# A change to a kernel

A Trainium2 kernel in Tile. Each change is traced through the code before it is run; then its result is given, and at the end why.

## The inputs

From the reference program:

~~~python
D_MODEL = 1024
BATCH = 1
SEQ = 1024
DEPTH = 1
D_FF = 2816
SSM_WIDTH = 512
SSM_GROUP = 16
SSM_GROUPS = SSM_WIDTH // SSM_GROUP
SSM_STATE = 64
DT_MIN = 1e-3
DT_MAX = 1e-1
ATT_HEADS = 8
ATT_HEAD_DIM = 64
ATT_WIDTH = ATT_HEADS * ATT_HEAD_DIM
GRID_W = 64
WIN_H = 8
WIN_W = 16
IN_COLS = SSM_WIDTH + 3 * ATT_WIDTH + 2 * D_MODEL
SPLITS = (SSM_WIDTH,
          SSM_WIDTH + ATT_WIDTH,
          SSM_WIDTH + 2 * ATT_WIDTH,
          SSM_WIDTH + 3 * ATT_WIDTH,
          SSM_WIDTH + 3 * ATT_WIDTH + D_MODEL)
EPS = 1e-6
NEG_INF = -1e30
kernel_name = "hybrid_s5_natten_macaron_encoder"
~~~

The reference program's inputs, by name, type and shape:

~~~text
x: float32 [1, 1024, 1024]
ffn1_norm: float32 [1, 1024]
ffn1_w_gate: float32 [1, 1024, 2816]
ffn1_w_up: float32 [1, 1024, 2816]
ffn1_w_down: float32 [1, 2816, 1024]
mix_norm: float32 [1, 1024]
w_in: float32 [1, 1024, 4096]
ssm_a_re_fwd: float32 [1, 32, 64]
ssm_a_im_fwd: float32 [1, 32, 64]
ssm_log_dt_fwd: float32 [1, 32]
ssm_b_re_fwd: float32 [1, 32, 64, 16]
ssm_b_im_fwd: float32 [1, 32, 64, 16]
ssm_c_re_fwd: float32 [1, 32, 16, 64]
ssm_c_im_fwd: float32 [1, 32, 16, 64]
ssm_a_re_bwd: float32 [1, 32, 64]
ssm_a_im_bwd: float32 [1, 32, 64]
ssm_log_dt_bwd: float32 [1, 32]
ssm_b_re_bwd: float32 [1, 32, 64, 16]
ssm_b_im_bwd: float32 [1, 32, 64, 16]
ssm_c_re_bwd: float32 [1, 32, 16, 64]
ssm_c_im_bwd: float32 [1, 32, 16, 64]
ssm_d: float32 [1, 512]
ssm_w_glu: float32 [1, 512, 512]
ssm_b_glu: float32 [1, 512]
att_rpb: float32 [1, 8, 15, 31]
w_branch_ssm: float32 [1, 512, 1024]
w_branch_att: float32 [1, 512, 1024]
w_out: float32 [1, 1024, 1024]
ffn2_norm: float32 [1, 1024]
ffn2_w_gate: float32 [1, 1024, 2816]
ffn2_w_up: float32 [1, 1024, 2816]
ffn2_w_down: float32 [1, 2816, 1024]
final_norm: float32 [1024]
~~~

## The kernel

This version passes the check below. Parts that the changes do not touch are left out, as marked.

~~~python
import itertools
import math
import concourse.bass as bass
import concourse.tile as tile
from concourse import mybir
F32 = mybir.dt.float32
F32R = mybir.dt.float32r
I32 = mybir.dt.int32
AF = mybir.ActivationFunctionType
ALU = mybir.AluOpType
PSUM = bass.MemoryType.PSUM
DRAM = bass.MemoryType.DRAM
P = 128
KD = 8
NT = 1024
HALF = 512
NF = 22
BLOCKS = [1, 3, 3, 3, 3, 3, 3, 3]
EPS = 1e-6
BIG = 1e30
G1, GM, G2, GF, DS, BG = 0, 8, 16, 24, 32, 36
NVEC = 40
NG = 32
NB = 16
RL = 240
PACE = 6
LAG = 4
FILL = (24, 3, 3)
FETCH = 36
GELU = (12, 8)
LEAD = (40,110)
def hs(half):
    return slice(half * HALF, half * HALF + HALF)
class Weights:
    def __init__(self, nc, pool):
        self.nc, self.pool = nc, pool
        self.units, self.loaded, self.split, self.at = [], 0, 0, 0
        self.raw, self.parts = {}, {}
    def plan(self, src):
        self.units.append(src)
    def load(self, upto):
        while self.loaded < min(upto, len(self.units)):
            src = self.units[self.loaded]
            n = src.shape[1]
            raw = self.pool.tile([P, 1024], F32, tag="wr", name="wr", bufs=3)
            self.nc.sync.dma_start(out=raw[:, :n], in_=src)
            self.raw[self.loaded] = (raw, n)
            self.loaded += 1
    def _split(self, upto):
        nc = self.nc
        while self.split < min(upto, len(self.units)):
            self.load(self.split + 1)
            raw, n = self.raw.pop(self.split)
            hi = self.pool.tile([P, 1024], F32R, tag="wh", name="wh", bufs=4)
            lo = self.pool.tile([P, 1024], F32R, tag="wl", name="wl", bufs=4)
            nc.scalar.copy(hi[:, :n], raw[:, :n])
            nc.vector.tensor_tensor(out=lo[:, :n], in0=raw[:, :n], in1=hi[:, :n].bitcast(F32), op=ALU.subtract)
            self.parts[self.split] = (hi, lo)
            self.split += 1
            self.load(self.split + 3)
    def next(self, ahead=2):
        self._split(self.at + 1 + ahead)
        got = self.parts.pop(self.at)
        self.at += 1
        return got
class Body:
    def __init__(self, nc, tc, a, out, dbg=None):
        self.nc, self.tc, self.a, self.out, self.dbg = nc, tc, a, out, dbg or {}
    def mm(self, out, lhsT, rhs, start=True, stop=True):
        self.nc.tensor.matmul(out, lhsT, rhs, start=start, stop=stop)
    def bank(self, name="ps"):
        return self.psum.tile([P, HALF], F32, tag="ps", name=name, bufs=8)
    def pair(self, dt, name, pool=None, tag="b"):
        pool = pool or self.big
        return [pool.tile([P, HALF], dt, tag=tag, name=f"{name}{i}") for i in (0, 1)]
    def square_add(self, st, h, eng=None):
        nc = self.nc
        if "acc" not in st:
            st["acc"] = self.const.tile([P, HALF], F32, tag="acc", name="acc", bufs=2)
            nc.scalar.activation(out=st["acc"], in_=h, func=AF.Square)
        else:
            sq = self.const.tile([P, HALF], F32, tag="sq", name="sq", bufs=2)
            nc.scalar.activation(out=sq, in_=h, func=AF.Square)
            (eng or nc.gpsimd).tensor_tensor(out=st["acc"], in0=st["acc"], in1=sq, op=ALU.add)
    def rsqrt(self, y, ps, t, m):
        nc = self.nc
        nc.scalar.activation(out=t, in_=ps, func=AF.Sqrt, bias=self.eps[:, 0:1])
        nc.vector.tensor_scalar(out=m, in0=ps, scalar1=EPS, scalar2=None, op0=ALU.add)
        nc.vector.reciprocal(y, t)
        nc.vector.tensor_tensor(out=t, in0=y, in1=y, op=ALU.mult)
        nc.vector.scalar_tensor_tensor(out=t, in0=t, scalar=-0.5, in1=m, op0=ALU.mult, op1=ALU.mult)
        nc.vector.scalar_tensor_tensor(out=y, in0=t, scalar=1.5, in1=y, op0=ALU.add, op1=ALU.mult)
    def rstd(self, st, half, then=None):
        nc = self.nc
        ps = self.bank()
        for t in range(4):
            self.mm(ps[:, 2 * t : 2 * t + 2], st["acc"][:, t * P : t * P + P], self.ones[:, 0:2])
        new = lambda n: self.const.tile([P, 8], F32, tag=n, name=n, bufs=2)
        y = self.rt[half] = new("rt")
        self.rsqrt(y, ps[:, 0:8], new("rtt"), new("rtm"))
        diag = self.const.tile([P, HALF], F32, tag="sq", name="diag", bufs=2)
# ... lines 102 to 106 left out
        def spread():
            ps = self.bank()
            self.mm(ps, self.ones, diag)
            self.rs[half] = self.const.tile([P, HALF], F32, tag="rs", name="rs", bufs=2)
            nc.scalar.copy(self.rs[half], ps)
            if then:
                then()
        self.defer(1, spread)
    def enter(self, h, k, half, gcol, u, pool, tag):
        nc = self.nc
        n = 16 if tag == "act" else None
        hi = pool.tile([P, HALF], F32R, tag=tag, name="uh", bufs=n)
        lo = pool.tile([P, HALF], F32R, tag=tag, name="ul", bufs=n)
        g = self.vecs[:, gcol + k : gcol + k + 1]
        nc.scalar.activation(out=hi, in_=h[k][half], func=AF.Copy, scale=g)
        nc.vector.scalar_tensor_tensor(
            out=lo, in0=h[k][half], scalar=g, in1=hi.bitcast(F32), op0=ALU.mult, op1=ALU.subtract
        )
        u[0][k][half], u[1][k][half] = hi, lo
    def new_u(self):
        return [[None, None] for _ in range(KD)], [[None, None] for _ in range(KD)]
    def defer(self, n, fn):
        self.later.append([n, fn])
    def poke(self):
        for item in list(self.later):
            item[0] -= 1
            if item[0] <= 0:
                self.later.remove(item)
                item[1]()
    def split(self, hi, lo, x):
        self.nc.scalar.copy(hi, x)
        self.nc.vector.tensor_tensor(out=lo, in0=x, in1=hi.bitcast(F32), op=ALU.subtract)
    def normed(self, h, gcol, u, place):
        sts = [{}, {}]
        def parts(d, half):
            self.enter(h, d, half, gcol, u, *place[half])
        def done(d, half):
            if half == 0 and d:
                parts(d - 1, 0)
            self.square_add(sts[half], h[d][half])
            if d == KD - 1:
                if half == 0:
                    parts(d, 0)
                else:
                    for k in range(KD):
                        parts(k, 1)
                self.defer(2, lambda: self.rstd(sts[half], half))
        done.sts = sts
        return done
    def passes(self, banks, w, cols, xh, xl, ks, halves=(0, 1), first=True, last=True):
        wh, wl = w
        n = len(ks)
        for part, xs in ((wh, (xh, xl)), (wl, (xh,))):
            for i, k in enumerate(ks):
                for j, x in enumerate(xs):
                    for half in halves:
                        st = first and part is wh and i == 0 and j == 0
                        sp = last and part is wl and i == n - 1
                        self.mm(banks[half], part[:, cols(i)], x[k][half], st, sp)
                        yield
    def run(self, gen):
        for _ in gen:
            pass
# ... lines 170 to 182 left out
    def ffn(self, h, uh, ul, done, side, fresh=False):
        nc, W = self.nc, self.W
        tile_f = {}
        col = lambda i: slice(i * P, i * P + P)
        def evac(f, gate, up, half):
            sg = self.tmp.tile([P, HALF], F32, tag="t1", name="sg", bufs=2)
            a = self.tmp.tile([P, HALF], F32, tag="t2", name="a", bufs=2)
            nc.vector.tensor_tensor(out=sg, in0=gate, in1=self.rs[half], op=ALU.mult)
            nc.scalar.activation(out=sg, in_=sg, func=AF.Silu)
            nc.vector.tensor_tensor(out=a, in0=up, in1=self.rs[half], op=ALU.mult)
            nc.vector.tensor_tensor(out=a, in0=a, in1=sg, op=ALU.mult)
            self.split(tile_f[f][0][half], tile_f[f][1][half], a)
        held, ended = [], []
        def settle():
            while held:
                evac(*held.pop(0))
        def gate_up(f):
            tile_f[f] = (self.pair(F32R, "ah"), self.pair(F32R, "al"))
            wg = W.next()
            wu = W.next() if f == 0 and fresh else None
            for halves in ((0,), (1,)) if f < 1 + fresh else ((0, 1),):
                g = {half: self.bank() for half in halves}
                u = None
                if wu and halves == (0,):
                    u = {0: self.bank()}
                    for k in range(KD):
                        for banks, w in ((g, wg), (u, wu)):
                            self.run(self.passes(banks, w, lambda i: col(k), uh, ul, [k], halves, k == 0, k == KD - 1))
                else:
                    self.run(self.passes(g, wg, col, uh, ul, range(KD), halves))
                self.poke()
                if f == 1 and halves == (1,):
                    settle()
                wu = wu or W.next()
                if not u:
                    u = {half: self.bank() for half in halves}
                    self.run(self.passes(u, wu, col, uh, ul, range(KD), halves))
                self.poke()
                held.extend((f, g[half], u[half], half) for half in halves)
            if f == 0 and not fresh:
                while self.later:
                    self.poke()
            if f or not fresh:
                settle()
            side()
        def down(f0, n, halves, final):
            xh = [tile_f[f0 + i][0] for i in range(n)]
            xl = [tile_f[f0 + i][1] for i in range(n)]
            for dp in range(4):
                w = W.next()
                while ended:
                    done(*ended.pop(0))
                for d in (0, 1):
                    banks = {half: self.bank() for half in halves}
                    c = lambda i: slice(i * 256 + d * P, i * 256 + d * P + P)
                    self.run(self.passes(banks, w, c, xh, xl, range(n), halves))
                    for half in halves:
                        t = h[2 * dp + d][half]
                        nc.vector.scalar_tensor_tensor(
                            out=t, in0=banks[half], scalar=0.5, in1=t, op0=ALU.mult, op1=ALU.add
                        )
                        if final:
                            ended.append((2 * dp + d, half))
                self.poke()
                side()
        f0, prev = 0, None
        for n in BLOCKS:
            for i in range(n):
                gate_up(f0 + i)
                if i == 0 and prev:
                    down(*prev, (0, 1), False)
            prev = (f0, n)
            f0 += n
        down(*prev, (0,), True)
        down(*prev, (1,), True)
        while ended:
            done(*ended.pop(0))
    def ssm_params(self, pool, keep):
        nc = self.nc
        raw = pool.tile([P, 3, NG], F32, name="sraw")
        nc.sync.dma_start(out=raw, in_=self.a["ssm_p"])
        are, aim, ldt = raw[:, 0, :], raw[:, 1, :], raw[:, 2, :]
        count = [0]
        def new():
            count[0] += 1
            return pool.tile([P, NG], F32, tag="sp", name=f"sp{count[0]}", bufs=14)
        def tt(x, y, op, out=None):
            out = new() if out is None else out
            nc.vector.tensor_tensor(out=out, in0=x, in1=y, op=op)
            return out
        def ts(x, s1, op0, s2=None, op1=None, out=None):
            out = new() if out is None else out
            if op1 is None:
                nc.vector.tensor_scalar(out=out, in0=x, scalar1=s1, scalar2=None, op0=op0)
            else:
                nc.vector.tensor_scalar(out=out, in0=x, scalar1=s1, scalar2=s2, op0=op0, op1=op1)
            return out
        def stt(x, s, y, op0, op1, out=None):
            out = new() if out is None else out
            nc.vector.scalar_tensor_tensor(out=out, in0=x, scalar=s, in1=y, op0=op0, op1=op1)
            return out
        MAGIC = 12582912.0
        def nearest(x, scale):
            n = ts(x, scale, ALU.mult, MAGIC, ALU.add)
            return ts(n, MAGIC, ALU.subtract, out=n)
        def exp(x):
# ... lines 289 to 300 left out
            e = pool.tile([P, NG], I32, tag="se", name="se", bufs=1)
# ... lines 302 to 343 left out
        L = pool.tile([P, 2, 9, NG], F32, name="lpow")
        def cmul(o, x, y, n):
            t = pool.tile([P, 4, NG], F32, tag="sc", name="sc", bufs=2)
            u = pool.tile([P, 4, NG], F32, tag="sc", name="sc", bufs=2)
            t, u = t[:, :n], u[:, :n]
            tt(x[0], y[0], ALU.mult, out=t)
            tt(x[1], y[1], ALU.mult, out=u)
            tt(t, u, ALU.subtract, out=o[0])
            tt(x[0], y[1], ALU.mult, out=t)
            tt(x[1], y[0], ALU.mult, out=u)
            tt(t, u, ALU.add, out=o[1])
        def lam(k, n=1):
            return (L[:, 0, k : k + n, :], L[:, 1, k : k + n, :])
        def wide(k, n):
            return tuple(x.to_broadcast([P, n, NG]) for x in lam(k))
# ... lines 359 to 371 left out
        self.f = keep.tile([P, 2, NG], F32, name="sf")
# ... lines 373 to 375 left out
        tt(ni, are, ALU.mult, out=u)
# ... lines 377 to 380 left out
        self.rho = keep.tile([P, NG], F32, name="rho")
# ... lines 382 to 384 left out
        self.rot = keep.tile([P, 7, 2, NG], F32, name="rot")
# ... lines 386 to 392 left out
        self.PW = keep.tile([P, 2, 8, NG], F32, name="pw")
        self.PO = keep.tile([P, 2, 8, NG], F32, name="po")
# ... lines 395 to 400 left out
    def ssm_k0(self, q):
        nc, pool = self.nc, self.ssm
        gs = slice(8 * q, 8 * q + 8)
        bc = pool.tile([P, 8, 64], F32, name="k0bc", bufs=1)
        nc.sync.dma_start(out=bc, in_=self.a["ssm_bc"][:, gs, :])
        yield
        bb = pool.tile([P, 4, P], F32, name="k0bb", bufs=1)
        t = pool.tile([P, P], F32, tag="lt", name="k0t", bufs=1)
# ... lines 409 to 415 left out
        ps = self.bank()[:, :P]
        self.mm(ps, bb[:, 0], bb[:, 2], True, False)
        self.mm(ps, bb[:, 1], bb[:, 3], False, True)
        o = pool.tile([P, P], F32, name="k0o", bufs=1)
# ... lines 420 to 426 left out
    def bbar(self, ore, oim, bc, gs, t, eng):
        n = bc.shape[1]
        fr = self.f[:, 0, gs].unsqueeze(2).to_broadcast([P, n, 16])
        fi = self.f[:, 1, gs].unsqueeze(2).to_broadcast([P, n, 16])
        br, bi = bc[:, :, 0:16], bc[:, :, 16:32]
        m = lambda o, x, y, op: eng.tensor_tensor(out=o, in0=x, in1=y, op=op)
        m(ore, br, fr, ALU.mult)
        m(t, bi, fi, ALU.mult)
        m(ore, ore, t, ALU.subtract)
        m(oim, bi, fr, ALU.mult)
        m(t, br, fi, ALU.mult)
        m(oim, oim, t, ALU.add)
    def load_bc(self, b):
        self.bc = self.ssm.tile([P, 2, 64], F32, tag="bc", name="bc", bufs=2)
        self.nc.sync.dma_start(out=self.bc, in_=self.a["ssm_bc"][:, 2 * b : 2 * b + 2, :])
    def ssm_prep(self, b):
# ... lines 443 to 447 left out
        pad = pool.tile([P, 2, 2, 2, 16], F32, tag="pad", name="pad", bufs=1)
        bb = pool.tile([P, 2, 2, 16], F32, tag="bb", name="bb", bufs=1)
        t = pool.tile([P, 2, 16], F32, tag="bt", name="bt", bufs=1)
# ... lines 451 to 456 left out
        nci = pool.tile([P, 2, 16], F32, tag="nci", name="nci", bufs=1)
# ... lines 458 to 461 left out
        le = pool.tile([P, 2, 2, 8, 16], F32, tag="le", name="le", bufs=1)
        lo = pool.tile([P, 2, 2, 8, 16], F32, tag="lo", name="lo", bufs=4)
# ... lines 464 to 468 left out
        ):
            t = pool.tile([P, 2, 8, 16], F32, tag=tag, name=tag, bufs=1)
# ... lines 471 to 478 left out
    def ssm_table(self, b):
        nc, pool, st = self.nc, self.ssm, self.ss[b]
        m = lambda o, x, y, op: nc.vector.tensor_tensor(out=o, in0=x, in1=y, op=op)
        if b % 2 == 0:
            tab = self.tab = pool.tile([P, 2, 4, P], F32, tag="tab", name="tab", bufs=1)
# ... lines 484 to 486 left out
            for i in range(7):
# ... lines 488 to 490 left out
                y = pool.tile([P, 2, 4, 64], F32, tag="tb", name="ty", bufs=1)[:, :, :, 0:n]
# ... lines 492 to 495 left out
                m(new[:, 1], new[:, 1], y[:, 0], ALU.add)
        st["tab"] = (self.tab, slice(2 * (b % 2), 2 * (b % 2) + 2))
    def ssm_operands(self, b):
        nc, pool, st = self.nc, self.ssm, self.ss[b]
        ps = self.bank()
        for c in (0, 1):
            for g in (0, 1):
                o = (2 * c + g) * P
                nc.tensor.transpose(ps[:, o : o + P], st["le"][:, c, g].rearrange("p s c -> p (s c)"), self.ident)
        let = pool.tile([P, 2, 2, P], F32, tag="let", name="let", bufs=2)
        nc.scalar.copy(let.rearrange("p a b c -> p (a b c)"), ps)
        st["let"] = let
        ps = self.bank()[0:32, 0 : 2 * P]
        for g in (0, 1):
            for c in (0, 1):
# ... lines 511 to 517 left out
        o = pool.tile([32, 2, P], F32, tag="ko", name="ko", bufs=1)
# ... lines 519 to 522 left out
    def ssm_loads(self, b):
        nc, pool, st = self.nc, self.ssm, self.ss[b]
        st["m"] = pool.tile([P, 2, P], F32, tag="mm", name="sm", bufs=3)
        st["u"] = pool.tile([P, 2, P], F32, tag="su", name="su", bufs=3)
        nc.sync.dma_start(out=st["u"], in_=self.zs[b])
        for g in (0, 1):
            src = bass.AP(
                tensor=self.rows.tensor, offset=self.rows.offset + (2 * b + g) * 16 * RL, ap=[[16, 8], [RL, 16], [1, P]]
            )
            nc.sync.dma_start(out=st["m"][:, g], in_=src)
    def ssm_enter(self, b):
        nc, pool, st = self.nc, self.ssm, self.ss[b]
        ps = self.bank().rearrange("p (c g j) -> p c g j", c=2, g=2)
        for c in (0, 1):
            for g in (0, 1):
                self.mm(ps[:, c, g], st["let"][:, c, g], st["u"][:, g])
        e = pool.tile([P, 2, 2, P], F32, tag="ev", name="ev", bufs=1)
        nc.scalar.copy(e[0:64], ps[0:64])
        nc.scalar.copy(e[64:128].rearrange("p c g j -> p (c g) j"), ps[64:128].rearrange("p c g j -> p (c g) j")[:, :, ::-1])
        st["e"] = e
    def rotate(self, x, st):
        nc, pool = self.nc, self.ssm
        tab, gs = st["tab"]
        c = tab[:, 0, gs, :].rearrange("p g j -> p (g j)")
        s = tab[:, 1, gs, :].rearrange("p g j -> p (g j)")
        ta = pool.tile([P, 2, 2 * P], F32, tag="ta", name="ta", bufs=1)
        tb = pool.tile([P, 2, 2 * P], F32, tag="tb", name="tb", bufs=1)
        xx = x.rearrange("p c g j -> p c (g j)")
        nc.vector.tensor_tensor(out=ta, in0=xx, in1=c.unsqueeze(1).to_broadcast([P, 2, 2 * P]), op=ALU.mult)
        nc.vector.tensor_tensor(out=tb, in0=xx, in1=s.unsqueeze(1).to_broadcast([P, 2, 2 * P]), op=ALU.mult)
        return ta, tb
    def ssm_scan(self, b):
        nc, pool, st = self.nc, self.ssm, self.ss[b]
        ta, tb = self.rotate(st["e"], st)
        yield
        w = pool.tile([P, 2, 2, P], F32, tag="ev", name="ww", bufs=1)
        f = lambda x: x.rearrange("p g j -> p (g j)")
# ... lines 560 to 567 left out
        ta, tb = self.rotate(w, st)
        yield
        s = self.sx
        f = lambda x: x.rearrange("p c (g j) -> p c g j", g=2)
# ... lines 572 to 579 left out
    def ssm_leave(self, b):
        nc, pool, st = self.nc, self.ssm, self.ss.pop(b)
        ps = self.bank()[:, 0 : 2 * P]
        for g in (0, 1):
            o = ps[:, g * P : g * P + P]
            self.mm(o, st["m"][:, g], st["u"][:, g], True, False)
            for c in (0, 1):
                self.mm(o, st["lo"][:, c, g].rearrange("p t c -> p (t c)"), st["s"][:, c, g], False, c == 1)
        y = pool.tile([P, 2, P], F32, tag="sy", name="sy", bufs=1)
        nc.scalar.copy(y.rearrange("p g j -> p (g j)"), ps)
# ... lines 590 to 592 left out
    def ssm_steps(self):
        self.sx = self.ssm.tile([P, 2, 2, P], F32, name="sx", bufs=1)
        self.nc.vector.memset(self.sx, 0.0)
        self.load_bc(0)
        k0 = [self.ssm_k0(q) for q in range(4)]
        next(k0[0])
        for n in range(NB + 4):
            if 0 <= n - 2 < NB:
                self.ssm_loads(n - 2)
            if 0 <= n - 3 < NB:
                self.ssm_enter(n - 3)
            yield
            scan = self.ssm_scan(n - 3) if 0 <= n - 3 < NB else iter(())
            next(scan, None)
            yield
            if 0 <= n - 4 < NB:
                self.ssm_leave(n - 4)
            yield
            next(scan, None)
            yield
            next(scan, None)
            if 0 <= n - 1 < NB:
                self.ssm_operands(n - 1)
            if n == 1 or (n % 4 == 0 and 0 < n < NB):
                next(k0[n // 4])
            yield
            if n < NB:
                self.ssm_prep(n)
            if n % 4 == 2 and n // 4 < 3:
                next(k0[n // 4 + 1])
            if n == 0 or (n % 4 == 3 and n // 4 < 3):
                next(k0[(n + 1) // 4])
            yield
            if 0 <= n - 2 < NB:
                self.ssm_table(n - 2)
            yield
    def plan_mix(self, W):
        a = self.a
# ... lines 631 to 634 left out
        for i in range(8):
            W.plan(a["w_v"][i % 4])
        for hp in range(4):
            W.plan(a["w_in"][4 + hp])
            W.plan(a["w_in"][8 + hp])
        for i in range(4):
            W.plan(a["w_glu"][i])
# ... lines 642 to 645 left out
    def ssm_inputs(self, u, pool, side):
        nc, W = self.nc, self.W
        col = lambda i: slice(i * P, i * P + P)
        view = lambda x: x.rearrange("p (c s r) -> p c s r", c=4, s=8)
        for c in range(4):
            w = W.next()
            z = pool.tile([P, NT], F32, tag="z", name="z", bufs=2)
            zv = z.rearrange("p (s r c) -> p c s r", s=8, r=16)
            waiting = []
            for halves in ((0,), (1,)) if c == 0 else ((0, 1),):
                banks = {half: self.bank() for half in halves}
                self.run(self.passes(banks, w, col, *u, range(KD), halves))
                self.poke()
                waiting += banks.items()
            while self.later:
                self.poke()
            for half, ps in waiting:
# ... lines 663 to 674 left out
    def gates(self, u):
        nc, W = self.nc, self.W
        for c in range(16):
            w = W.next()
            banks = [self.bank(), self.bank()]
            yield from self.passes(banks, w, lambda i: slice(i * P, i * P + P), *u, range(KD))
            for half in (0, 1):
                g = self.ssm.tile([P, HALF], F32, tag="g", name="g", bufs=2)
                nc.scalar.copy(g, banks[half])
                nc.sync.dma_start(out=self.gs[c, :, hs(half)], in_=g)
    def values(self, u, V):
        nc, W = self.nc, self.W
        for half in (0, 1):
            banks = [self.bank() for _ in range(4)]
            for q in range(4):
                wh, wl = W.next()
                for part, xs in ((wh, u), (wl, u[:1])):
                    for i in (0, 1):
                        k = 2 * q + i
                        for j, x in enumerate(xs):
                            for t in range(4):
                                self.mm(
                                    banks[t], x[k][half][:, t * P : t * P + P], part[:, i * HALF : i * HALF + HALF],
                                    k == 0 and j == 0 and part is wh, k == KD - 1 and part is wl,
                                )
                                yield
            for t in range(4):
                v = self.big.tile([P, HALF], F32, tag="b", name="V")
                nc.scalar.activation(out=v, in_=banks[t], func=AF.Copy, scale=self.rt[half][:, 2 * t : 2 * t + 1])
                V.append(v)
    def heads(self, u):
        nc, W = self.nc, self.W
        box = {}
        def queries_keys(hp, own, stage):
            got = []
            for which in (0, 1):
                w = W.next()
                banks = [self.bank(), self.bank()]
                if hp == 3 and which:
                    for k in range(KD):
                        yield from self.passes(
                            banks, w, lambda i: slice(k * P, k * P + P), *u, [k], (0, 1), k == 0, k == KD - 1
                        )
                else:
                    yield from self.passes(banks, w, lambda i: slice(i * P, i * P + P), *u, range(KD))
                place = (self.big, "b", None) if own else (self.mix, "qk", 8)
                hi, lo = ([place[0].tile([P, HALF], F32R, tag=place[1], name="qk", bufs=place[2]) for _ in (0, 1)] for _ in (0, 1))
                scale = 1.0 if which else -0.125
                for half in (0, 1):
                    t = stage.tile([P, HALF], F32, tag="st", name="qt", bufs=4)
                    nc.vector.tensor_tensor(out=t, in0=banks[half], in1=self.rs[half], op=ALU.mult)
                    nc.scalar.activation(out=hi[half], in_=t, func=AF.Copy, scale=scale)
                    nc.vector.scalar_tensor_tensor(
                        out=lo[half], in0=t, scalar=scale, in1=hi[half].bitcast(F32), op0=ALU.mult, op1=ALU.subtract
                    )
                got.append((hi, lo))
            box[hp] = got
        return queries_keys, box
    def attend(self, V, queries_keys, box, y, s, at):
        nc, pool = self.nc, self.mix
        def fill(n=0):
            for _ in range(n):
                if next(filler, "end") == "end":
                    return
        bm = self.bm
        def window(c):
            return max(c - 1, 0), min(c + 1, 7)
        def scores(h, c):
            (qh, ql), (kh, kl) = box[h // 2]
            e = h % 2
            r = slice(64 * e, 64 * e + 64)
            lo, hi = window(c)
            ps = self.bank()
            q = slice((c % 4) * P, (c % 4) * P + P)
            runs = []
            for half in (0, 1):
                a, b = max(lo, 4 * half), min(hi, 4 * half + 3)
                if a <= b:
                    runs.append((half, a, b))
            for half, a, b in runs:
                o = ps[:, (a - lo) * P : (b - lo + 1) * P]
                kk = slice((a - 4 * half) * P, (b - 4 * half + 1) * P)
                for i, (x, y) in enumerate(((qh, kh), (ql, kh), (qh, kl))):
                    self.mm(o, x[c // 4][r, q], y[half][r, kk], i == 0, i == 2)
            return ps
        def soften(h, c, ps):
            lo, hi = window(c)
            n = (hi - lo + 1) * P
            t = bm[h][0 if 0 < c < 7 else 1]
            f0 = P if c == 0 else 0
            s = pool.tile([P, 384], F32, tag="s", name="s", bufs=LAG + 2)
            sm = pool.tile([P, 4], F32, tag="sm", name="sm", bufs=LAG + 2)
            nc.vector.tensor_tensor_reduce(
                out=s[:, :n], in0=ps[:, :n], in1=t[:, f0 : f0 + n], scale=1.0, scalar=3.0e38,
                op0=ALU.add, op1=ALU.min, accum_out=sm[:, 0:1],
            )
            nc.scalar.activation(
                out=s[:, :n], in_=s[:, :n], func=AF.Exp, bias=sm[:, 0:1], scale=-1.0, accum_out=sm[:, 1:2]
            )
            return s, sm
        def normalise(c, got):
            s, sm = got
            lo, hi = window(c)
            n = (hi - lo + 1) * P
            nc.vector.reciprocal(sm[:, 2:3], sm[:, 1:2])
            nc.vector.tensor_scalar(out=s[:, :n], in0=s[:, :n], scalar1=sm[:, 2:3], scalar2=None, op0=ALU.mult)
            return s
        def turn(c, s):
            lo, hi = window(c)
            n = hi - lo + 1
            ps = self.bank()
            for i in range(n):
                nc.tensor.transpose(ps[:, i * P : i * P + P], s[:, i * P : i * P + P], self.ident)
            pt = pool.tile([P, 384], F32, tag="pt", name="pt", bufs=4)
            nc.scalar.copy(pt[:, : n * P], ps[:, : n * P])
            return pt
        out = {}
        def values(h, c, pt):
            lo, hi = window(c)
            r = slice(64 * (h % 2), 64 * (h % 2) + 64)
            half = c // 4
            if c % 4 == 0:
                out["ps"] = self.bank()
            o = out["ps"][r, (c % 4) * P : (c % 4) * P + P]
            d = slice(h * 64, h * 64 + 64)
            for i in range(lo, hi + 1):
                self.mm(o, V[i][:, d], pt[:, (i - lo) * P : (i - lo + 1) * P], i == lo, i == hi)
            if c % 4 == 3 and h < 6:
                t = pool.tile([P, HALF], F32, tag="yh", name="yh", bufs=2)
                nc.vector.tensor_copy(t[r], out["ps"][r])
                nc.sync.dma_start(out=self.ya[h // 2, r, hs(half)], in_=t[r])
            elif c % 4 == 3:
                for x in at:
                    if h == 6:
                        x[3][half] = self.big.tile([P, HALF], F32R, tag="b", name="at")
                self.split(at[0][3][half][r], at[1][3][half][r], out["ps"][r])
        items = [(h, c) for h in range(8) for c in range(8)]
        jobs = [(y, self.sd, i, half, 0.5) for i in range(4) for half in (0, 1)]
        jobs += [(at, self.ya, i, half, 1.0) for i in range(3) for half in (0, 1)]
        stage, loaded = {}, []
        end = len(items)
        held, ending = [], iter(())
        filler = itertools.chain(*(queries_keys(hp, hp % 2 == 0, pool) for hp in (1, 2, 3)), self.glu(y, held))
        for n in range(end + LAG + 2):
            if n % 8 == 4 and n // 8 + 1 < 8:
                self.bias(n // 8 + 1)
            fill(FILL[0] if n < 1 else 0)
            if n < end:
                stage[n] = soften(*items[n], scores(*items[n]))
            if n == end - 1:
                ending = self.glu_end(held, s)
                self.run(filler)
            if 0 <= n - 1 < end:
                stage[n - 1] = normalise(items[n - 1][1], stage[n - 1])
            if n >= end:
                next(ending, None)
            fill(FILL[1])
            if 0 <= n - LAG < end:
                stage[n - LAG] = turn(items[n - LAG][1], stage[n - LAG])
            fill(FILL[2])
            if 0 <= n - LAG - 2 < end:
                values(*items[n - LAG - 2], stage.pop(n - LAG - 2))
            if n >= FETCH:
                if loaded and n > FETCH + 1 and (len(jobs) < 4 or len(jobs) > 4 or n > 61):
                    self.fetched(loaded.pop(0))
                if jobs and len(loaded) < 2:
                    loaded.append(self.fetch(jobs.pop(0), pool))
        self.run(ending)
        while jobs or loaded:
            if loaded:
                self.fetched(loaded.pop(0))
            if jobs:
                loaded.append(self.fetch(jobs.pop(0), pool))
    def bias(self, h):
        nc, pool = self.nc, self.pre
        raw = pool.tile([P, 384], F32, tag="raw", name="raw", bufs=1)
        src = self.a["rpb"][h]
        nc.sync.dma_start(out=raw, in_=bass.AP(tensor=src.tensor, offset=src.offset, ap=[[1, P], [1, 384]]))
        self.bm[h] = []
        for i in (0, 1):
            t = pool.tile([P, 384], F32, tag="bm", name="bm", bufs=4)
            nc.gpsimd.tensor_tensor(out=t, in0=self.mask[:, i, :], in1=raw[:, ::-1], op=ALU.subtract)
            self.bm[h].append(t)
    def ssm_outputs(self, i):
        nc = self.nc
        y = self.tmp.tile([P, NT], F32, tag="y", name="y", bufs=2)
        nc.sync.dma_start(out=y, in_=self.ys[i * P : i * P + P])
        return y
    def gelu(self):
        nc = self.nc
        view = lambda x: x.rearrange("p (t r c) -> p c t r", t=4, r=16)
        ys, fs, qs = {}, {}, {}
        ys[0] = self.ssm_outputs(0)
        yield
        for n in range(9):
            i, j = n // 2, n % 2
            if n < 8:
                if j == 0:
                    if i < 3:
                        ys[i + 1] = self.ssm_outputs(i + 1)
                    fs[i] = [self.tmp.tile([P, HALF], F32, tag="yf", name="yf", bufs=4) for _ in (0, 1)]
                yj = ys[i][:, hs(j)]
                q = qs[n] = self.tmp.tile([P, HALF], F32, tag="gq", name="gq", bufs=2)
# ... lines 878 to 880 left out
            if n:
                i, j = (n - 1) // 2, (n - 1) % 2
                q, yj = qs.pop(n - 1), ys[i][:, hs(j)]
                nc.scalar.activation(out=q, in_=q, func=AF.Tanh, scale=math.sqrt(2.0 / math.pi))
                for half in (0, 1):
                    fv = fs[i][half].rearrange("p (c t r) -> p c t r", c=4, t=8)
                    c = slice(4 * half, 4 * half + 4)
                    nc.vector.scalar_tensor_tensor(
                        out=fv[:, :, 4 * j : 4 * j + 4], in0=view(q)[:, c], scalar=1.0, in1=view(yj)[:, c],
                        op0=ALU.add, op1=ALU.mult,
                    )
                if j:
                    for half in (0, 1):
                        nc.sync.dma_start(out=self.sd[i, :, hs(half)], in_=fs[i][half])
            yield
    def glu(self, y, held):
        nc, W = self.nc, self.W
        for d in range(4):
            w = W.next()
            banks = [self.bank(), self.bank()]
            yield from self.passes(banks, w, lambda i: slice(i * P, i * P + P), *y, range(4))
            for half in (0, 1):
                t, g = (self.big.tile([P, HALF], F32, tag="b", name="gy") for _ in (0, 1))
                nc.scalar.activation(
                    out=g, in_=banks[half], func=AF.Identity, bias=self.vecs[:, BG + d : BG + d + 1]
                )
                nc.gpsimd.tensor_tensor(
                    out=t, in0=y[0][d][half].bitcast(F32), in1=y[1][d][half].bitcast(F32), op=ALU.add
                )
                held.append((d, half, g, t))
    def glu_end(self, held, s):
        nc = self.nc
        for _, _, g, _ in held:
            nc.scalar.activation(out=g, in_=g, func=AF.Sigmoid)
        yield
        for d, half, g, t in held:
            nc.vector.tensor_tensor(out=t, in0=t, in1=g, op=ALU.mult)
            hi, lo = (self.big.tile([P, HALF], F32R, tag="b", name="sp") for _ in (0, 1))
            self.split(hi, lo, t)
            s[0][d][half], s[1][d][half] = hi, lo
            yield
    def fetch(self, job, pool):
        t = pool.tile([P, HALF], F32, tag="st", name="ft", bufs=4)
        self.nc.sync.dma_start(out=t, in_=job[1][job[2], :, hs(job[3])])
        return job, t
    def fetched(self, got):
        (out, _, i, half, scale), t = got
        nc = self.nc
        hi, lo = (self.big.tile([P, HALF], F32R, tag="b", name="fp") for _ in (0, 1))
        nc.scalar.activation(out=hi, in_=t, func=AF.Copy, scale=scale)
        nc.vector.scalar_tensor_tensor(
            out=lo, in0=t, scalar=scale, in1=hi.bitcast(F32), op0=ALU.mult, op1=ALU.subtract
        )
        out[0][i][half], out[1][i][half] = hi, lo
    def merge(self, s, a):
        nc, W = self.nc, self.W
        mh, ml, g, bs, ba = [], [], {}, {}, {}
        def load():
            if loads:
                d, half = loads.pop(0)
                ready.append((d, half))
                for i in (0, 1):
                    t = self.tmp.tile([P, HALF], F32, tag="gl", name="gl", bufs=6) if d else self.big.tile(
                        [P, HALF], F32, tag="b", name="gl"
                    )
                    g[d, i, half] = t
                    nc.sync.dma_start(out=t, in_=self.gs[8 * i + d, :, hs(half)])
        def scaled(u):
            for i in (0, 1):
                t = g[u[0], i, u[1]]
                nc.vector.tensor_tensor(out=t, in0=t, in1=self.rs[u[1]], op=ALU.mult)
        def sigmoid(u):
            for i in (0, 1):
                t = g[u[0], i, u[1]]
                nc.scalar.activation(out=t, in_=t, func=AF.Sigmoid)
        def product(x, w, o, half, ks=range(4), ps=None):
            banks = {half: ps or self.bank()}
            col = lambda i: slice((o + ks[i]) * P, (o + ks[i]) * P + P)
            self.run(self.passes(banks, w, col, *x, ks, (half,), 0 in ks, 3 in ks))
            return banks[half]
        loads = [(d, half) for d in range(KD) for half in (0, 1)]
        ready = []
        for _ in range(5):
            load()
        for _ in range(4):
            scaled(ready[0])
            sigmoid(ready.pop(0))
        ahead = [W.next(), W.next(1)]
        for d in (0, 1):
            for half in (0, 1):
                ba[d, half] = product(a, ahead[d], 4, half, (0, 1, 2))
        for d in (0, 1):
            for half in (0, 1):
                bs[d, half] = product(s, ahead[d], 0, half)
        for d in range(KD):
            w = ahead.pop(0) if ahead else W.next()
            pool, tag, n = (self.big, "b", None) if d < 4 else (self.tmp, "act", 16)
            hi, lo = ([pool.tile([P, HALF], F32R, tag=tag, name="m", bufs=n) for _ in (0, 1)] for _ in (0, 1))
            for half in (0, 1):
                x, y = g.pop((d, 0, half)), g.pop((d, 1, half))
                ps = bs.pop((d, half)) if d < 2 else product(s, w, 0, half)
                nc.vector.tensor_tensor(out=x, in0=x, in1=ps, op=ALU.mult)
                ps = product(a, w, 4, half, (3,), ba.pop((d, half))) if d < 2 else product(a, w, 4, half)
                nc.vector.tensor_tensor(out=y, in0=y, in1=ps, op=ALU.mult)
                nc.gpsimd.tensor_tensor(out=x, in0=x, in1=y, op=ALU.add)
                u = ready.pop(0) if d and ready else None
                if u:
                    scaled(u)
                self.split(hi[half], lo[half], x)
                if u:
                    sigmoid(u)
                if d:
                    load()
            mh.append(hi)
            ml.append(lo)
        return mh, ml
    def project(self, m, h, done):
        nc, W = self.nc, self.W
        for half in (0, 1):
            for d in range(KD):
                w = W.next()
                ps = {half: self.bank()}
                self.run(self.passes(ps, w, lambda i: slice(i * P, i * P + P), *m, range(KD), (half,)))
                self.poke()
                nc.vector.tensor_tensor(out=h[d][half], in0=h[d][half], in1=ps[half], op=ALU.add)
                done(d, half)
    def build(self):
        nc, tc, a = self.nc, self.tc, self.a
        pool = lambda name, bufs=1, **kw: tc.tile_pool(name=name, bufs=bufs, **kw)
        with pool("const") as const, pool("w", 3) as wp, pool("big", 48) as big, pool("dram", space=DRAM) as dram, pool(
            "psum", 8, space=PSUM
        ) as psum, tc.manual_schedule():
# ... lines 1013 to 1015 left out
            scratch = lambda name, shape: dram.tile(shape, F32, name=name)
# ... lines 1017 to 1028 left out
            self.vecs = const.tile([P, NVEC], F32, name="vecs")
# ... lines 1030 to 1036 left out
            self.ident = const.tile([P, P], F32, name="ident")
            nc.sync.dma_start(out=self.ident, in_=a["ident"])
            self.ones = const.tile([P, P], F32, name="ones")
            nc.vector.memset(self.ones, 1.0 / NT)
            self.eps = const.tile([P, 1], F32, name="eps")
# ... lines 1042 to 1044 left out
            with pool("ffn1", 2) as self.tmp:
                u = self.new_u()
                place = ((self.tmp, "act"), (big, "b"))
                for half in (0, 1):
                    for k in range(KD):
                        self.enter(h, k, half, G1, u, *place[half])
                        if half == 0 and k < 2:
                            W._split(k + 1)
                W._split(3)
# ... lines 1054 to 1059 left out
                def done1(d, half):
                    mix_done(d, half)
                    nc.sync.dma_start(out=self.hd[d][:, hs(half)], in_=h[d][half])
                self.ffn(h, *u, done1, nothing, True)
            with pool("keep") as keep:
                with pool("sp") as sp:
                    g = self.ssm_params(sp, keep)
                    self.ssm_inputs(um, sp, lambda: (next(g, None), next(g, None), next(g, None)))
                    self.run(g)
                with pool("ssm") as self.ssm:
                    self.ss = {}
                    g = self.ssm_steps()
                    V = []
                    rest = itertools.chain(self.gates(um), self.values(um, V))
                    for n, _ in enumerate(rest):
                        if n % PACE == 0 and not LEAD[0] < n < LEAD[1] and next(g, "end") == "end":
                            break
                    self.run(g)
            yp, s, at = (([[None, None] for _ in range(4)], [[None, None] for _ in range(4)]) for _ in (0, 1, 2))
            with pool("pre") as self.pre:
                self.bm = {}
                self.mask = self.pre.tile([P, 2, 384], F32, name="mask")
                nc.sync.dma_start(out=self.mask, in_=a["mask"])
                with pool("glu") as self.tmp:
                    queries_keys, box = self.heads(um)
                    g = self.gelu()
                    next(g)
                    self.bias(0)
                    rest = itertools.chain(rest, queries_keys(0, True, self.tmp))
                    for n, _ in enumerate(rest):
                        if n > GELU[0] and n % GELU[1] == 0:
                            next(g, None)
                    self.run(g)
                with pool("mix") as self.mix:
                    self.attend(V, queries_keys, box, yp, s, at)
            with pool("ffn2", 2) as self.tmp:
                m = self.merge(s, at)
                h = [self.pair(F32, "h2") for _ in range(KD)]
                for half in (0, 1):
# ... lines 1099 to 1103 left out
                def finish(half):
                    for k in range(KD):
                        t = h[k][half]
                        eng = nc.vector if half and k % 3 < 2 else nc.gpsimd
                        eng.tensor_tensor(out=t, in0=t, in1=self.rs[half], op=ALU.mult)
                        nc.sync.dma_start(out=self.out[k][:, hs(half)], in_=t)
                def done2(d, half):
                    t = h[d][half]
                    self.square_add(sts[half], t, nc.vector if half else nc.gpsimd)
                    nc.scalar.activation(out=t, in_=t, func=AF.Copy, scale=self.vecs[:, GF + d : GF + d + 1])
                    if d == KD - 1:
                        self.defer(1, lambda: self.rstd(sts[half], half, lambda: finish(half)))
                self.ffn(h, *u, done2, nothing)
                while self.later:
                    self.poke()
def layout(inputs):
# ... lines 1120 to 1122 left out
    def tiles(w, n=P):
        k, m = w.shape
        return c(w.reshape(k // P, P, m // n, n).transpose(2, 1, 0, 3).reshape(m // n, P, k // P * n))
    a = {}
    x = f["x"][0].reshape(16, 64, 1024).transpose(2, 1, 0)
# ... lines 1128 to 1146 left out
    a["ssm_p"] = c(np.stack([both("ssm_a_re").T, both("ssm_a_im").T, dt.T], axis=1))
    bs = [both(n).transpose(1, 0, 2) for n in ("ssm_b_re", "ssm_b_im")]
    cs = [
        np.concatenate([f[f"{n}_fwd"][0], f[f"{n}_bwd"][0]], axis=2).transpose(2, 0, 1) for n in ("ssm_c_re", "ssm_c_im")
    ]
    a["ssm_bc"] = c(np.concatenate(bs + cs, axis=2))
    r = f["att_rpb"][0].transpose(0, 2, 1)
    flat = np.zeros((8, 520), r.dtype)
# ... lines 1155 to 1162 left out
    a["ident"] = np.eye(P, dtype=np.float32)
    return a
def program(nc, arrays):
    a = {
        n: nc.dram_tensor(f"in_{n}", v.shape, mybir.dt.from_np(v.dtype), kind="ExternalInput").ap()
        for n, v in arrays.items()
    }
    out = nc.dram_tensor("out", (KD, P, NT), F32, kind="ExternalOutput").ap()
    with tile.TileContext(nc) as tc:
        Body(nc, tc, a, out).build()
def kernel(**inputs):
    import numpy as np
    import concourse.bacc as bacc
    from concourse.bass_utils import run_bass_kernel_spmd
    arrays = layout(inputs)
    nc = bacc.Bacc("TRN2", target_bir_lowering=False, num_devices=1)
    program(nc, arrays)
    r = run_bass_kernel_spmd(nc, [{f"in_{n}": v for n, v in arrays.items()}], core_ids=[0])
    y = np.asarray(r.results[0]["out"]).reshape(1024, 64, 16).transpose(2, 1, 0).reshape(1, 1024, 1024)
    return np.ascontiguousarray(y)
~~~

## The check

Each version is built for the chip and then run in the instruction-level simulator with its race detector on. The run must end, and the outputs must be finite and agree with the reference within bounds. A version can fail by a data race, a semaphore race, a deadlock, NaN or inf, wrong values, a read of memory that it has not written, or a refusal by the build. The simulator fills memory that was never written with NaN and refuses most reads of bytes that still belong to an earlier tile. Tile gives a tile its slot at its first write; tiles of one tag take their slots in the order in which the code first writes them, while other ready work may be reordered; a deadlock over slots is found when the kernel is built.

## Change 1, to the kernel above

~~~diff
--- before.py
+++ after.py
@@ -27,6 +27,8 @@
 LAG = 4
 FILL = (24, 3, 3)
 FETCH = 36
+GLU = 43
+LATE = 58
 GELU = (12, 8)
 LEAD = (40,110)
 def hs(half):
@@ -814,7 +816,9 @@
         stage, loaded = {}, []
         end = len(items)
         held, ending = [], iter(())
-        filler = itertools.chain(*(queries_keys(hp, hp % 2 == 0, pool) for hp in (1, 2, 3)), self.glu(y, held))
+        filler = itertools.chain(
+            *(queries_keys(hp, hp % 2 == 0, pool) for hp in (1, 2, 3)), self.glu(y, held), self.merge_ahead(at)
+        )
         for n in range(end + LAG + 2):
             if n % 8 == 4 and n // 8 + 1 < 8:
                 self.bias(n // 8 + 1)
@@ -823,28 +827,24 @@
                 stage[n] = soften(*items[n], scores(*items[n]))
             if n == end - 1:
                 ending = self.glu_end(held, s)
-                self.run(filler)
             if 0 <= n - 1 < end:
                 stage[n - 1] = normalise(items[n - 1][1], stage[n - 1])
             if n >= end:
                 next(ending, None)
-            fill(FILL[1])
+            fill(FILL[1] + (n > GLU))
             if 0 <= n - LAG < end:
                 stage[n - LAG] = turn(items[n - LAG][1], stage[n - LAG])
             fill(FILL[2])
             if 0 <= n - LAG - 2 < end:
                 values(*items[n - LAG - 2], stage.pop(n - LAG - 2))
-            if n >= FETCH:
-                if loaded and n > FETCH + 1 and (len(jobs) < 4 or len(jobs) > 4 or n > 61):
+            for _ in range((n >= FETCH + 2) + (n < GLU)):
+                if loaded and (len(jobs) != 4 or n > LATE):
                     self.fetched(loaded.pop(0))
+            for _ in range((n >= FETCH) + (n < GLU)):
                 if jobs and len(loaded) < 2:
                     loaded.append(self.fetch(jobs.pop(0), pool))
+        self.run(filler)
         self.run(ending)
-        while jobs or loaded:
-            if loaded:
-                self.fetched(loaded.pop(0))
-            if jobs:
-                loaded.append(self.fetch(jobs.pop(0), pool))
     def bias(self, h):
         nc, pool = self.nc, self.pre
         raw = pool.tile([P, 384], F32, tag="raw", name="raw", bufs=1)
@@ -932,9 +932,17 @@
             out=lo, in0=t, scalar=scale, in1=hi.bitcast(F32), op0=ALU.mult, op1=ALU.subtract
         )
         out[0][i][half], out[1][i][half] = hi, lo
+    def merge_ahead(self, a):
+        W = self.W
+        ahead, ba = self.ahead = [W.next(), W.next(1)], {}
+        for d in (0, 1):
+            banks = [self.bank(), self.bank()]
+            yield from self.passes(banks, ahead[d], lambda i: slice((4 + i) * P, (5 + i) * P), *a, range(3), (0, 1), True, False)
+            for half in (0, 1):
+                ba[d, half] = banks[half]
     def merge(self, s, a):
         nc, W = self.nc, self.W
-        mh, ml, g, bs, ba = [], [], {}, {}, {}
+        mh, ml, g, bs = [], [], {}, {}
         def load():
             if loads:
                 d, half = loads.pop(0)
@@ -965,10 +973,7 @@
         for _ in range(4):
             scaled(ready[0])
             sigmoid(ready.pop(0))
-        ahead = [W.next(), W.next(1)]
-        for d in (0, 1):
-            for half in (0, 1):
-                ba[d, half] = product(a, ahead[d], 4, half, (0, 1, 2))
+        ahead, ba = self.ahead
         for d in (0, 1):
             for half in (0, 1):
                 bs[d, half] = product(s, ahead[d], 0, half)
~~~

### Trace

1. The hunks, in order.
 - Constants `GLU = 43` and `LATE = 58` are added.
 - `filler` gains `self.merge_ahead(at)` as its last generator.
 - `self.run(filler)` leaves `n == end - 1` and now follows the loop.
 - `fill(FILL[1] + (n > GLU))` adds one matmul per trip after trip 43.
 - The `if n >= FETCH` block becomes two counted loops over `fetched` and `fetch` (tag `st`, 4 slots in mix; tag `b`, 48 slots in `big`; DRAM `self.sd`, `self.ya`). The closing `while jobs or loaded` goes.
 - `merge_ahead` takes two weight pairs and four PSUM banks; `merge` reads them from `self.ahead`.

2. Filler length. One `passes` over 8 ks yields 8 * (4 + 2) = 48, so `queries_keys` yields 96 and three of them 288. `glu` yields 4 * 24 = 96. `merge_ahead` yields 2 * 18 = 36. Trip 0 consumes 24 + 3 + 3 = 30 and each later trip 6, so after trip 43 the count is 30 + 258 = 288. At seven per trip, `glu` runs from trip 44 and yield 384 falls in trip 57. `merge_ahead` starts there with yield 385 and ends with 420 in trip 62. The `self.run(filler)` after the loop only finishes the tail.

3. Are `y` and `at` set in Python before `passes` indexes them? That depends on the counted loops:
 `for _ in range((n >= FETCH + 2) + (n < GLU)):` guards `fetched`, and
 `for _ in range((n >= FETCH) + (n < GLU)):` guards `fetch`.
 Trip 0: the counts are 0 + 1 and 0 + 1. Nothing is loaded, and `fetch` takes job 0. Trip 1: `fetched` job 0, fetch job 1. So the work starts at trip 0; before, it began at trip 36.

4. The run continued. After trip k, 13 - k jobs remain. Trip 8 fetches job 8, the first `self.ya` job. Trip 9 leaves 4 jobs. In trip 10 `len(jobs) != 4` is false and `n > LATE` is false, so no `fetched`; one fetch follows, as only one is loaded. Trip 11 has 3 jobs and resumes. Trip 13 fetches the last job, and trips 14 and 15 enter jobs 12 and 13. No entry of `y` or `at[.][0..2]` is None at trips 44 and 57, so indexing closes. The removed tail loop had nothing left to do either.

5. Does the early fetch read `ya` before its writer? `ya[0]` half 0 is completed by `values` for h = 1, c = 3, item 11, at trip 11 + 6 = 17. Its first half-rows (h = 0, c = 3) come at trip 9. Job 8 reads it at trip 8. `self.ya` is scratch whose printed writer is `values`, so program order puts this read ahead of every write: a second fault, for the simulator if the build gets that far.

6. Are there slots in tag `b` at trip 1? The setup of `um` is left out, but it is read by `ssm_inputs`, `gates`, `values` and `queries_keys` after pool `ffn1` closes, and `big` is the pool that spans all of these. That gives 8 * 2 * 2 = 32 tiles. `V` holds 8. `box[0]` is `own`, hence in `big`: 2 * 4 = 8. The sum is 48 of `pool("big", 48)`: full.

7. What frees them? `um` is last read by hp 3 with `which` = 1, which spans yields 241 to 288. After trip 35 the count is 240, so those matmuls run in trips 36 to 43: exactly the old `FETCH = 36`. `box[0]` serves heads 0 and 1, whose scores end at trip 15. `V` lives until the last `values`.

8. Demand before that. `fetched` creates `hi, lo` in tag `b` for every job: 14 * 2 = 28 tiles by trip 15. The first tiles of `box[2]` follow yield 96 + 48 = 144, so they are made at yield 145 in trip 20. In tag order the 28 come first. Before `um` goes, only the 8 slots of `box[0]` can return.

9. Could reordering of ready work avoid it? `box[2]` needs slots after all 28, so at least 20 more must come from `um`. The hp 3 `which` = 1 matmuls write banks of tag `ps` obtained in trip 36. The score bank of trip 32 (head 4) is earlier in the same tag and must be first written before them. That write reads `box[2]`. The cycle is: `box[2]` waits on `fetched` tiles, these on `um`, `um` on matmuls whose bank follows the head 4 scores, those scores on `box[2]`. It does not depend on how an engine's queue is ordered.

10. In written order the stop is sooner. The ScalarE copy of job 0 in trip 1 waits for a `b` slot. `tc.manual_schedule()` keeps ScalarE in written order, so the Exp of item 2 stands behind it. Its transposes in trip 6 precede, on TensorE, the first possible last read of `box[0]` in trip 11.

11. Remaining places.
 - Banks: `merge_ahead` holds 4 of 8 from about trip 57, leaving 4 for scores, turns and two `values` banks; rotation is tight, but the build does not get there.
 - Weights: `ahead` keeps two pairs of `wh`/`wl` with 4 slots, and `W.next(1)` prepares one more, so 3 are used.
 - Flags: `passes(..., True, False)` starts each bank once at k = 0, and `merge` continues with `ks` = (3,), where `0 in ks` is false. Each half has its own bank, so no start clears another group's bits.
 - Columns `(4 + i) * P` equal `(o + ks[i]) * P` with o = 4.

12. Weighing. The slot cycle of steps 6 to 9 holds on every schedule and is met while the kernel is built. The premature read of `ya` would be met only in simulation. The forecast is a deadlock over slots of tag `b`.

Verdict before the run: it deadlocks (chance of passing: 3 in 100).

### Result

The version deadlocked.

~~~text
DeadlockException: Deadlock detected!
Tile fp_9077 (needed by I-9079, InstActivation from kernel.py::930) is waiting for a slot of tag 'b' of pool 'big' (bufs=48); all of that tag's slots are held by V_8626, V_8628, V_8630, V_8632, V_8822, V_8824, V_8826, V_8828, qk_8929, qk_8930, qk_8931, qk_8932, qk_8997, qk_8998, qk_8999, qk_9000, uh_4541, uh_4577, uh_4585, uh_4621, uh_4629, uh_4665, uh_4673, uh_4680, uh_4844, uh_4848, uh_4852, uh_4856, uh_4860, uh_4864, uh_4868, uh_4872, ul_4542, ul_4578, ul_4586, ul_4622, ul_4630, ul_4666, ul_4674, ul_4681, ul_4845, ul_4849, ul_4853, ul_4857, ul_4861, ul_4865, ul_4869, ul_4873.
Tile wr_9165 (needed by I-9166, InstDMACopy from kernel.py::48) is waiting for a slot of tag 'wr' (without tag= or offset=, a tile's tag is its name) of pool 'w' (bufs=3); all of that tag's slots are held by wr_8834, wr_8945, wr_9017.
Tile ps_9186 (needed by I-9187, InstMatmult from kernel.py::72) is waiting for a slot of tag 'ps' (without tag= or offset=, a tile's tag is its name) of pool 'psum' (bufs=8); all of that tag's slots are held by ps_9019, ps_9020, ps_9083, ps_9105, ps_9136, ps_9167, ps_9168, ps_9172.
If the tiles on a line above must be live at the same time, raise bufs= for their tag or give some of them another tag.
  line 1184, in kernel: program(nc, arrays)
  line 1176, in program: with tile.TileContext(nc) as tc:
~~~

## Trying a fix

Steps 6 and 10 found it: `fp_9077` in `fetched` waits on 8 V, 8 qk and 32 uh/ul, all 48 slots. The counts must be zero before `FETCH`. Step 4 missed that `LATE = 58` then enters `at` after trip 57 indexes it; 50 mends that.

~~~diff
--- before.py
+++ after.py
@@ -29,5 +29,5 @@
 FETCH = 36
 GLU = 43
-LATE = 58
+LATE = 50
 GELU = (12, 8)
 LEAD = (40,110)
@@ -838,8 +838,8 @@
             if 0 <= n - LAG - 2 < end:
                 values(*items[n - LAG - 2], stage.pop(n - LAG - 2))
-            for _ in range((n >= FETCH + 2) + (n < GLU)):
+            for _ in range((n >= FETCH + 2) * (1 + (n < GLU))):
                 if loaded and (len(jobs) != 4 or n > LATE):
                     self.fetched(loaded.pop(0))
-            for _ in range((n >= FETCH) + (n < GLU)):
+            for _ in range((n >= FETCH) * (1 + (n < GLU))):
                 if jobs and len(loaded) < 2:
                     loaded.append(self.fetch(jobs.pop(0), pool))
~~~

Jobs 0 to 7 enter in trips 38 to 41, behind the `um` tiles that each trip frees. Jobs 8 to 13 enter in trips 51 to 56, before `merge_ahead`; job 13 is fetched in trip 54, after its `ya` writer in trip 53. Tag `b` peaks at V 8, y 16, glu 12 and at 12: 48, exactly full. The last glu tiles reuse y slots. Banks peak near 7 of 8. The tight fit is the main risk. Chance of passing: 86 in 100.

The patched version passed the check.

The run confirms the three lines together; it was not made on a chip. The patch cures the fault and gives up only fetches before trip 36 and `fetched` calls before trip 38. No line was tested alone; of the two counts, only that of `fetched` takes slots of tag `b`.

"Step 4 missed": not so; with the unrepaired counts `at` is filled by trip 15.

"48, exactly full": not in trip 56. Six `y[1]` tiles have their last reads by trip 55, which leaves 42. The tag is full earlier, from trip 28 into trip 36: V 8, `box[2]` 8 and `um` 32.

"Banks peak near 7 of 8": `merge` then holds all 8, four in `ba` and four in `bs`.

## Why change 1 failed

The deciding rule is the check's: a tile takes its slot at its first write. Under `tc.manual_schedule()` each engine also keeps the written order, so a write that waits for a slot holds up everything written after it on its engine.

Before the change, `if n >= FETCH` protected these lines: no `fetched` tile was written before the k-ordered passes of `hp == 3 and which` began to release `um`, one k and four tiles per trip. The multiplied counts restore that guard.

On a chip. The build stops while the instructions are being ordered, so no program exists and nothing reaches a chip.

The trace in hindsight. The forecast was right. Steps 6, 7 and 10 decided it; the list of holders bears out the 32 `um` tiles, whose setup is left out.

Step 2, "only finishes the tail": request 421 falls in trip 62, so `filler` is already exhausted there.

Step 11, "holds 4 of 8 from about trip 57": two banks from trip 57, four only from yield 403, in trip 60. Also "`W.next(1)` prepares one more": the preceding `W.next()` already split that third unit; the total of 3 stands.

The early read of `ya` in step 5 is real by the code, but no run reached it. The patched version lacks it: job 8 is fetched in trip 41, after the writes of trips 9 and 17. The cycle of step 9 was not reached.

To carry over. When a change replaces a guard on a tile's first write, such as `if n >= FETCH`, evaluate the new condition from trip 0 and count the tag's live tiles where it first lets a tile be written. Where no slot is free, check that one can be freed without waiting for that write.
